# A change to a kernel

A Trainium2 kernel in raw Bass. Each change is traced through the code before it is run; then its result is given, and at the end why.

## The inputs

From the reference program:

~~~python
D_MODEL = 2048
BATCH = 1
SEQ = 128
DEPTH = 2
DEC_BATCH = 1
DEC_SEQ = 128
PAST_LEN = 128
GRID_W = 64
D_MIX = D_MODEL
HEAD_DIM = 128
N_HEADS = (D_MIX // 2) // HEAD_DIM
N_KV_HEADS = 2
GROUP = N_HEADS // N_KV_HEADS
D_ATTN = N_HEADS * HEAD_DIM
D_KV = N_KV_HEADS * HEAD_DIM
ROPE_THETA = 10000.0
Q_BLOCK = 128
D_CONV = D_MIX // 4
CONV_WIDTH = 3
D_RWKV = D_MIX // 4
RWKV_HEAD = 64
RWKV_HEADS = D_RWKV // RWKV_HEAD
DECAY_RANK = 32
A_RANK = 32
GATE_RANK = 96
D_RWKV_IN = 3 * D_RWKV + DECAY_RANK + A_RANK + GATE_RANK
D_IN = D_ATTN + 2 * D_KV + 3 * D_CONV + D_RWKV_IN
SPLIT_IN = [D_ATTN, D_ATTN + D_KV, D_ATTN + 2 * D_KV, D_ATTN + 2 * D_KV + D_CONV,
            D_ATTN + 2 * D_KV + 2 * D_CONV, D_ATTN + 2 * D_KV + 3 * D_CONV]
SPLIT_RWKV = [D_RWKV, 2 * D_RWKV, 3 * D_RWKV, 3 * D_RWKV + DECAY_RANK,
              3 * D_RWKV + DECAY_RANK + A_RANK]
D_FF = -(-(8 * D_MODEL) // (3 * 256)) * 256
N_MOD = 6
EPS = 1e-6
GN_EPS = 64e-5
def setup_inputs(seed: int = 0) -> dict:
    key = jax.random.key(seed)
    ks = jax.random.split(key, 32)
    def nrm(i, shape, scale):
        return jax.random.normal(ks[i], shape, jnp.float32) * scale
    L, D = DEPTH, D_MODEL
    return {
        'x_prompt': nrm(0, (BATCH, SEQ, D), 1.0),
        'x_sample': nrm(1, (DEC_BATCH, DEC_SEQ, D), 1.0),
        'cache_k': nrm(2, (DEC_BATCH, L, PAST_LEN, N_KV_HEADS, HEAD_DIM), 1.0),
        'cache_v': nrm(3, (DEC_BATCH, L, PAST_LEN, N_KV_HEADS, HEAD_DIM), 1.0),
        'state_rwkv': nrm(4, (DEC_BATCH, L, 2, RWKV_HEADS, RWKV_HEAD, RWKV_HEAD), 0.1),
        'c': nrm(5, (DEC_BATCH, D), 1.0),
        'c_ctx': nrm(6, (D,), 1.0),
        'w_ada': nrm(7, (L, D, N_MOD * D), D ** -0.5),
        'b_ada': nrm(8, (L, N_MOD * D), 0.01),
        'norm_g': 1.0 + nrm(9, (L, 4, D), 0.05),
        'w_in': nrm(10, (L, D, D_IN), D ** -0.5),
        'q_norm': 1.0 + nrm(11, (L, HEAD_DIM), 0.05),
        'k_norm': 1.0 + nrm(12, (L, HEAD_DIM), 0.05),
        'conv_w': nrm(13, (L, CONV_WIDTH, D_CONV), CONV_WIDTH ** -0.5),
        'rwkv_mu': 0.5 + nrm(14, (L, D_RWKV_IN), 0.1),
        'rwkv_w0': nrm(15, (L, 2, D_RWKV), 1.0),
        'rwkv_w_up': nrm(16, (L, 2, DECAY_RANK, D_RWKV), 0.1),
        'rwkv_a0': nrm(17, (L, 2, D_RWKV), 0.1),
        'rwkv_a_up': nrm(18, (L, 2, A_RANK, D_RWKV), 0.1),
        'rwkv_g_up': nrm(19, (L, GATE_RANK, D_RWKV), GATE_RANK ** -0.5),
        'rwkv_k_k': 0.85 + nrm(20, (L, D_RWKV), 0.02),
        'rwkv_k_a': 1.0 + nrm(21, (L, D_RWKV), 0.02),
        'rwkv_r_k': nrm(22, (L, RWKV_HEADS, RWKV_HEAD), 0.1),
        'rwkv_ln_g': 1.0 + nrm(23, (L, D_RWKV), 0.05),
        'rwkv_ln_b': nrm(24, (L, D_RWKV), 0.01),
        'w_out': nrm(25, (L, D_MIX, D), D_MIX ** -0.5),
        'w_gate': nrm(26, (L, D, D_FF), D ** -0.5),
        'w_up': nrm(27, (L, D, D_FF), D ** -0.5),
        'w_down': nrm(28, (L, D_FF, D), D_FF ** -0.5),
    }
def setup_inputs(seed=0):
    import zlib
    import numpy as np
    out = dict(_drawn_inputs(seed))
    spreads = {}
    factors = {'state_rwkv': 8.0, 'q_norm': 8.0, 'rwkv_ln_g': 6.694, 'rwkv_ln_b': 54.455}
    for name, (base, spread) in spreads.items():
        noise = np.random.default_rng([zlib.crc32(name.encode()), seed]).standard_normal(out[name].shape)
        drawn = base * np.exp(spread * noise) if base else spread * noise
        out[name] = __import__('jax').numpy.asarray(drawn.astype(out[name].dtype))
    for name, factor in factors.items():
        out[name] = (out[name] * factor).astype(out[name].dtype)
    return out
~~~

## The kernel

This version passes the check below. Parts that the changes do not touch are left out, as marked.

~~~python
from contextlib import ExitStack
import numpy as np
import concourse.bass as bass
from concourse import mybir
F32 = mybir.dt.float32
F32R = mybir.dt.float32r
U32 = mybir.dt.uint32
ALU = mybir.AluOpType
ACT = mybir.ActivationFunctionType
AX = mybir.AxisListType.X
P = 128
LAYERS = 2
D = 2048
KT = D // P
NW = 512
# ... lines 16 to 46 left out
Q_LAYER = Q_FFN + FF_TILES * 6
ADA_EARLY = 8
FFN_CHUNKS = 3 * CPT
C_ID, C_BO, C_BM, C_LV = 0, 128, 256, 384
# ... lines 51 to 58 left out
COL_MU, COL_W0, COL_A0, COL_KK, COL_KA, COL_RK, COL_LG, COL_LB, COL_CV = 0, 14, 22, 30, 34, 38, 42, 46, 50
# ... lines 60 to 62 left out
COLS = COL_B + 6 * KT
VSTEPS, FSTEPS = 68, 27
# ... lines 65 to 97 left out
def hybrid_trunk(nc, A, O):
    ctx = ExitStack()
    with ctx:
# ... lines 101 to 105 left out
        actH = sb("actH", [P, KT, 256], F32R)
        actL = sb("actL", [P, KT, 256], F32R)
# ... lines 108 to 112 left out
        col = sb("col", [P, COLS])
# ... lines 114 to 124 left out
        mixF = sb("mixF", [P, 12, 256])
# ... lines 126 to 128 left out
        bank = [ctx.enter_context(nc.psum_tensor(f"bank{i}", [P, NW], F32)) for i in range(8)]
        ident = con[:, C_ID:C_ID + P]
        blk1 = con[:, C_BO:C_BO + P]
# ... lines 132 to 147 left out
        with ExitStack() as ph:
            uT = sb("uT", [P, 14, 2, 130], F32, ph)
            with ExitStack() as ph2:
# ... lines 151 to 153 left out
                ksq = sb("ksq", [P, 2, P], F32, ph2)
                nrm = sb("nrm", [P, 2, P], F32, ph2)
# ... lines 156 to 162 left out
                E1 = sb("E1", [P, 2, 2, 129], F32, ph2)
                E2 = sb("E2", [P, 2, 2, 129], F32, ph2)
                amid = sb("amid", [P, 8], F32, ph2)
                kd = sb("kd", [P, 2, 2, P], F32, ph2)
                KR = sb("KR", [P, 2, 2, 2, P], F32, ph2)
                be = sb("be", [P, 2, 2, P], F32, ph2)
                ga = sb("ga", [P, 2, 2, P], F32, ph2)
# ... lines 170 to 173 left out
                rows3 = sb("rows3", [P, 2, NW], F32, ph2)
# ... lines 175 to 195 left out
        bg0 = kd
        CT = tmp3[:].rearrange("p n g t -> p (n g t)")[:, 0:8 * HALF].rearrange("p (d s t) -> p d s t", d=2, s=4)
        U = ga[:].rearrange("p d g t -> p (d g t)").rearrange("p (d s t) -> p d s t", d=2, s=4)
        Rs = sa_[:, 2:4].rearrange("p d g t -> p (d g) t")
        SA = be[:].rearrange("p d g t -> p (d g) t")
# ... lines 201 to 217 left out
        rr_v, rp_T = sem("rr_v"), sem("rp_T")
# ... lines 219 to 225 left out
        u_T, u_a, u_v, mix_hi = sem("u_T"), sem("u_a"), sem("u_v"), sem("mix_hi")
# ... lines 227 to 231 left out
        rw_bo, rw_bon, rw_bg, rw_bgT, rw_bgs = sem("rw_bo"), sem("rw_bon"), sem("rw_bg"), sem("rw_bgT"), sem("rw_bgs")
        rw_mA = sem("rw_mA")
        rw_bv, rw_lo = sem("rw_bv"), sem("rw_lo")
        rw_R, rw_Rs, rw_SA, rw_SAs = sem("rw_R"), sem("rw_Rs"), sem("rw_SA"), sem("rw_SAs")
        lv_X0, lv_C, lv_U, lv_Us, lv_XM, lv_X = (sem(n) for n in ("lv_X0", "lv_C", "lv_U", "lv_Us", "lv_XM", "lv_X"))
# ... lines 237 to 261 left out
        class Steps:
# ... lines 263 to 266 left out
            def mark(self, ins):
                ins.then_inc(self.s, 1)
                self.n += 1
            def sync(self):
                self.eng.wait_ge(self.s, self.base + self.n)
            def step(self, ins):
                self.mark(ins)
                self.sync()
            def end(self):
# ... lines 276 to 278 left out
        def col1(c):
            return col[:, c:c + 1]
        def dyn(ap, start, size):
            return ap[:, bass.ds(start, size)]
        block = ctx.enter_context(nc.Block())
        @block.sync
        def _(sp):
# ... lines 286 to 293 left out
            def load_tile(q, w, n0, width=NW):
                for c in range(CPT):
                    load(q, c, w[:, 2 * c:2 * c + 2, bass.ds(n0, width)], width)
            def load_down(q, w, j):
                for c in range(2 * OUT_TILES):
                    n0 = (c // 2) * NW
                    load(q, c, w[:, bass.ds(j * 4 + 2 * (c % 2), 2), n0:n0 + NW])
# ... lines 301 to 337 left out
        def _(act):
# ... lines 339 to 344 left out
            def tile_done(q):
                act.wait_ge(chunk_used, q * 4 + (CPT + SLOTS))
            def evac(q, out, b, width=NW):
                tile_done(q)
# ... lines 349 to 352 left out
            def norm(it, tf, sh):
                act.wait_ge(nt_m, it + 1)
                for b in range(8):
# ... lines 356 to 368 left out
                    act.activation(actH[:, 4 * kq:4 * kq + 4, g * P:(g + 1) * P],
                                   tf[:, b % 2].rearrange("p (k t) -> p k t", k=4), ACT.Copy).then_inc(nt_hi, 1)
            def parameters(l, part):
# ... lines 372 to 375 left out
                if part == 0:
# ... lines 377 to 382 left out
                if part == 1:
                    for c, name in ((COL_KK, "rwkv_k_k"), (COL_KA, "rwkv_k_a"), (COL_LG, "rwkv_ln_g"), (COL_LB, "rwkv_ln_b")):
                        put(prm[c:c + 4, 0, :], row(A[name][l]))
                if part == 2:
                    put(prm[COL_RK:COL_RK + 4, 0, :], A["rwkv_r_k"][l].rearrange("(r a) b -> r (a b)", a=2))
# ... lines 388 to 390 left out
                if part == 3:
# ... lines 392 to 396 left out
                if part == 4:
# ... lines 398 to 444 left out
            def heads_out(l, g):
                act.wait_ge(at_O, (l * 2 + g) * 2 + 1)
                act.activation(mixF[:, 0:4, g * P:(g + 1) * P], bank[6][:].rearrange("p (h t) -> p h t", h=4),
# ... lines 448 to 461 left out
            def rwkv(l):
# ... lines 463 to 465 left out
                for f in range(FT):
                    it = kept(act, l * FT + f)
                    qa = kept(act, l * Q_LAYER + Q_ADA2 + f * 8)
                    act.activation(wS[:], wla[:, :, bass.ds(f * P, P)], ACT.Copy)
                    act.activation(gS[:], wg[:, bass.ds(f * P, P)], ACT.Copy).then_inc(rw_stage, 1)
                    act.wait_ge(rw_lo, it + 1)
                    act.wait_ge(rw_lr, it + 1)
                    for d in range(2):
                        e = act.activation(sig[d], bank[1][:, d * 256:(d + 1) * 256], ACT.Sigmoid,
                                           bias=dyn(col, f + (COL_W0 + 4 * d), 1))
                    e.then_inc(rw_sig, 1)
                    for d in range(2):
                        e = act.activation(aa[d], bank[2][:, d * 256:(d + 1) * 256], ACT.Sigmoid,
                                           bias=dyn(col, f + (COL_A0 + 4 * d), 1))
                    e.then_inc(rw_aa, 1)
                    act.wait_ge(rw_ns, it + 1)
                    act.activation(ksq[:], nrm[:], ACT.Sqrt).then_inc(rw_rs, 1)
                    act.wait_ge(rw_VS, it + 1)
                    act.activation(Vt[:], bank[3][:, 0:256].rearrange("p (g c) -> p g c", g=2), ACT.Copy).then_inc(rw_Vt, 1)
                    act.wait_ge(rw_c, it + 1)
                    for d in range(2):
                        for g in range(2):
                            n = 2 * d + g
                            act.activation(E1[:, d, g], cs[:, d, g], ACT.Exp, bias=amid[:, n:n + 1], scale=-ALPHA)
                            e = act.activation(E2[:, d, g], cs[:, d, g], ACT.Exp, bias=amid[:, 4 + n:5 + n], scale=ALPHA)
                    e.then_inc(rw_E, 1)
                    part = bass.ds(f * 3, 3)
                    act.activation(actH[:, part], mixF[:, part], ACT.Copy).then_inc(mix_hi, 1)
                    act.wait_ge(rw_R, it + 1)
                    act.activation(Rs, bank[6][:].rearrange("p (n i) -> p n i", n=4), ACT.Copy).then_inc(rw_Rs, 1)
                    def levels(n, q, first=False):
                        for w in range(2):
                            for d in range(2):
                                if w or not first:
# ... lines 500 to 506 stand in the diff
                    levels(it * (2 * LEVELS), qa + 2, first=True)
                    for v in range(1, LEVELS // 2):
                        levels(kept(act, it * (2 * LEVELS) + v * 4), kept(act, qa + 2 + v * 2))
                    for half, (done, said) in enumerate(((rw_S1, rw_S1s), (rw_SA, rw_SAs))):
                        act.wait_ge(done, it + 1)
                        for d in range(2):
                            hs = halves[d][half]
                            e = act.activation(SA[hs, 2 * d:2 * d + 2], bank[7][hs, 2 * d * P:(2 * d + 2) * P].rearrange(
                                "p (n i) -> p n i", n=2), ACT.Copy, scale=-1.0)
                        e.then_inc(said, 1)
                    act.wait_ge(rw_ST, it + 1)
                    act.activation(STs[:], bank[1][:, 0:2 * RH].rearrange("p (d j) -> p d j", d=2), ACT.Copy).then_inc(ST_v, 1)
                    act.wait_ge(ST_v, it + 1)
                    for d in range(2):
                        act.dma_start(O["new_rwkv"][0][l][d].rearrange("(f h) i j -> f (h i) j", h=2)[f],
                                      STs[:, d]).then_inc(st_out, 16)
                    if f == FT - 1:
                        hi(l * Q_LAYER + Q_WOUT, 0, 2)
                    act.wait_ge(rw_yc, it + 1)
                    act.activation(yy[1], yy[0], ACT.Square).then_inc(rw_y2, 1)
                    act.wait_ge(rw_vs, it + 1)
                    act.activation(yy[3], yy[2], ACT.Sqrt).then_inc(rw_vr, 1)
                    act.wait_ge(rw_o, it + 1)
                    act.activation(actH[:, bass.ds(f + 12, 1), :], yy[0].unsqueeze(1), ACT.Copy).then_inc(rw_hi, 1)
                    act.wait_ge(st_out, it * 32 + 32)
                    settle(act)
            def ffn(l):
                ql = l * Q_LAYER
                def gate(q, j):
                    tile_done(q)
# ... lines 537 to 584 left out
            for l in range(LAYERS):
                ql = kept(act, l * Q_LAYER)
                squares(xs, x)
                if l == 0:
                    for part in range(5):
                        parameters(l, part)
# ... lines 591 to 643 left out
        def _(pool):
# ... lines 645 to 652 left out
            for l in range(LAYERS):
                pool.wait_ge(sq_in, l * 8 + 2)
                settle(pool)
                pool.tensor_scalar(ms, ss, 1.0 / D, EPS, ALU.mult, ALU.add).then_inc(ms_in, 1)
# ... lines 657 to 677 left out
                for f in range(FT):
                    it = kept(pool, l * FT + f)
                    for h in range(2):
                        hs = slice(RH * h, RH * h + RH)
                        e = pool.tensor_copy(s0bd[hs, :, hs], s0all[hs, :, bass.ds(f, 1), :].rearrange("p d f j -> p (d f) j"))
# ... lines 683 to 702 left out
                    for d in range(2):
                        e = pool.tensor_tensor(X[:, d, :, HALF:P], CT[:, d], unit, ALU.add)
# ... lines 705 to 707 left out
                    for v in range(1, LEVELS):
                        n = kept(pool, it * (2 * LEVELS) + v * 2)
                        for d in range(2):
                            pool.wait_ge(lv_U, n + (d + 1))
                            settle(pool)
                            pool.tensor_tensor(CT[:, d], AC[:, d],
                                               con[:, bass.ds(v * HALF + C_LV, HALF)].unsqueeze(1).broadcast_to([P, 4, HALF]),
# ... lines 715 to 726 left out
        def _(pe):
            def mm(out, a, b, start=True, stop=True):
                return pe.matmul(out, a, b, start=start, stop=stop, skip_group_check=True)
            def gemm(s, banks, width=NW, normed=None, mixed=None):
                for c in range(CPT):
# ... lines 732 to 736 left out
                    for n in range(2):
                        k = 2 * c + n
                        for g in range(2):
                            out = bank[banks[g]][:, 0:width]
                            Hk, Lk = actH[:, k, g * P:(g + 1) * P], actL[:, k, g * P:(g + 1) * P]
                            mm(out, Hk, hiW[:, c % LEAD, n, 0:width], k == 0, False)
                            mm(out, Hk, loW[:, c % SLOTS, n, 0:width], False, False)
                            e = mm(out, Lk, hiW[:, c % LEAD, n, 0:width], False, k == KT - 1)
# ... lines 745 to 748 left out
            def ada_chunks(q, c0, c1, b, k0=None):
                for c in range(c0, c1):
                    pe.wait_ge(raw_full[c % SLOTS], q * 8 + 16 * (c // SLOTS + 1))
                    for n in range(2):
                        k = 2 * c + n if k0 is None else k0 + 2 * (c - c0) + n
                        strip = 32 * (k % 4)
                        e = mm(bank[b][strip:strip + 32, :], csR[:, 2 * k:2 * k + 32], rawW[:, c % SLOTS, n], k < 4, k >= KT - 4)
                    e.then_inc(chunk_used, 1)
            def turn_rows(rows, b):
                for j in range(4):
                    e = mm(bank[b][:, 2 * j:2 * j + 2], rows[:, j * P:(j + 1) * P], con[:, C_SELT:C_SELT + 2])
# ... lines 760 to 767 left out
            def residual(it, part):
                pe.wait_ge(rg_m, it + 1)
                for g in range(2):
                    for n in range(4):
                        for j in range(4):
                            e = mm(bank[4 * g + n][:, j * P:(j + 1) * P],
                                   modT[:, part, 4 * n + j, g:g + 1].broadcast_to([P, P]), ident)
# ... lines 775 to 785 left out
            def win(l, i0, i1):
                sl = l * S_LAYER
                for i in range(i0, i1):
# ... lines 789 to 795 left out
                    for n in range(2):
                        k = 2 * c + n
                        for g in range(2):
                            out = bank[2 * (t % 2) + g][:, 0:width]
                            Hk, Lk = actH[:, k, g * P:(g + 1) * P], actL[:, k, g * P:(g + 1) * P]
                            mm(out, Hk, hiW[:, i % LEAD, n, 0:width], k == 0, False)
                            mm(out, Hk, loW[:, i % SLOTS, n, 0:width], False, False)
                            e = mm(out, Lk, hiW[:, i % LEAD, n, 0:width], False, k == KT - 1)
# ... lines 804 to 824 left out
            def scores(l, g):
# ... lines 826 to 832 left out
                for h in range(NH):
                    e = mm(bank[4 + h // per][:, (h % per) * nk:(h % per) * nk + nk], qT[:, h], kT[:, h // 4, 0:nk])
# ... lines 835 to 844 left out
            def heads_out(l, g):
                it = l * 2 + g
                evacuated(l, 2)
                for v in range(NKV):
                    pe.wait_ge((at_pa, at_pv)[v], it + 1)
                    for k in range(g + 1):
                        V = proj[:, g, D_QK + v * HD:D_QK + (v + 1) * HD] if k == 0 else ctxv[:, v]
                        e = mm(bank[6 + v][:], V, pT[:, k, 4 * v:4 * v + 4].rearrange("p h t -> p (h t)"), k == 0, k == g)
# ... lines 853 to 890 left out
            def rwkv(l):
                pe.wait_ge(u_v, l * 3 + 3)
                settle(pe)
                for f in range(FT):
                    it = kept(pe, l * FT + f)
                    qa = kept(pe, l * Q_LAYER + Q_ADA2 + f * 8)
                    flat = lambda t: t.rearrange("p g t -> p (g t)")
                    ada_chunks(qa, 0, 8, 7)
# ... lines 899 to 901 left out
                    for d in range(2):
                        mm(bank[1][:, d * 256:(d + 1) * 256], wS[0:32, d], flat(xwa[0:32]))
                        mm(bank[2][:, d * 256:(d + 1) * 256], wS[32:64, d], flat(xwa[32:64]))
                    mm(bank[6][:, 0:256], gS[:], flat(xg[:])).then_inc(rw_lr, 1)
                    pe.wait_ge(rw_sq, it + 1)
                    mm(bank[0][:, 0:256], blk1, flat(ksq[:])).then_inc(rw_nrm, 1)
                    pe.wait_ge(rw_v, it + 1)
                    pe.wait_ge(rw_s0, it + 2)
                    for g in range(2):
                        pe.transpose(bank[3][:, g * P:(g + 1) * P], rkv[:, 2, g], ident)
                    for d in range(2):
                        e = pe.transpose(bank[3][:, 256 + d * P:256 + (d + 1) * P], s0bd[:, d], ident)
                    e.then_inc(rw_VS, 1)
                    pe.wait_ge(rr_v, it * 4 + 1)
                    ada_chunks(qa + 2, 0, 6, 7)
                    pe.wait_ge(rw_sig, it + 1)
                    for d in range(2):
                        pe.wait_ge(rw_kr, it * 2 + (d + 1))
                        if d == 1:
                            pe.wait_ge(rw_Vt, it + 1)
                            pe.wait_ge(rw_S0s, it + 1)
                        for m, left in enumerate((be, ga)):
                            if d == 1 and m == 1:
                                pe.wait_ge(rw_mA, it * 2 + 1)
                                settle(pe)
                            for g in range(2):
                                for h in range(2):
                                    hs = slice(RH * h, RH * h + RH)
                                    e = mm(bank[AB_BANK[d][m][h]][:, g * 256:(g + 1) * 256], left[hs, d, g],
                                           KR[hs, d, g].rearrange("p a t -> p (a t)"))
                        e.then_inc(rw_A, 1)
                    ada_chunks(qa + 2, 6, 8, 7)
                    pe.wait_ge(rw_m, it * 2 + 2)
                    for d in range(2):
                        for g in range(2):
                            n = 2 * d + g
                            if g == 1:
                                mm(bank[6][:, n * P:(n + 1) * P], KR[:, d, g, 0], S0s[:, d], True, False)
                            for h in range(2):
# ... lines 941 to 949 stand in the diff
                            for d in range(2):
                                pe.wait_ge(lv_C, n + (2 * w + d + 1))
                                pe.wait_ge(lv_X, n + (2 * w + d + 1))
                                settle(pe)
                                for s in range(4):
                                    for hs in halves[0]:
                                        e = mm(bank[d][hs, s * HALF:(s + 1) * HALF], CT[hs, d, s], X[hs, d, s, 0:HALF])
                                e.then_inc(lv_U, 1)
                            if w == 1 and first:
                                pe.wait_ge(lv_X0, it + 1)
                            for d in range(2):
                                if w == 0 and first:
                                    continue
                                pe.wait_ge(lv_Us, m + (2 * w + d - 1))
                                settle(pe)
                                for s in range(4):
                                    for hs in halves[0]:
                                        out = bank[2 + d][hs, s * P:(s + 1) * P]
                                        mm(out[:, 0:HALF], X[hs, d, s, HALF:P], U[hs, d, s])
                                        e = mm(out[:, HALF:P], U[hs, d, s], X[hs, d, s, HALF:P])
                                e.then_inc(lv_XM, 1)
# ... lines 971 to 983 stand in the diff
                        levels(it * (2 * LEVELS) + v * 4, it * (2 * LEVELS - 2) + v * 4, v, first=v == 0)
                    pe.wait_ge(rw_bgs, it + 1)
                    pe.wait_ge(lv_X, it * (2 * LEVELS) + (2 * LEVELS + 2))
                    for half, (ready, done) in enumerate(((rw_Rs, rw_S1), (rw_R2, rw_SA))):
                        pe.wait_ge(ready, it + 1)
                        settle(pe)
                        for g in range(2):
                            for h in range(2):
                                for d in range(2):
                                    n, hs = 2 * d + g, halves[d][half]
                                    e = mm(bank[7][hs, n * P + h * RH:n * P + (h + 1) * RH], X[hs, d, 2 * g + h, HALF:P],
                                           Rs[hs, n, h * RH:(h + 1) * RH])
                        e.then_inc(done, 1)
                        ada_chunks(qa + 6, 4 * half, 4 * half + 2, 3)
                        if half == 0:
# ... lines 999 to 1004 stand in the diff
                                    for d in range(2):
                                        n, (one, two) = 2 * d + g, halves[d]
                                        e = mm(bank[6][two, n * P + h * RH:n * P + (h + 1) * RH],
                                               AE[one, d, 2 * g + h, two], SA[one, n, h * RH:(h + 1) * RH])
                            e.then_inc(rw_W2, 1)
                            ada_chunks(qa + 6, 2, 4, 3)
                    pe.wait_ge(rw_SAs, it + 1)
                    for g in range(2):
                        if g == 1:
                            mm(bank[0][:, P:256], S0s[:, 0], KR[:, 0, 1, 1], True, False)
                            mm(bank[0][:, P:256], S0s[:, 1], KR[:, 1, 1, 1], False, False)
                        for h in range(2):
                            hs = slice(RH * h, RH * h + RH)
                            for d in range(2):
                                mm(bank[0][hs, g * P:(g + 1) * P], SA[:, 2 * d + g, hs], AE[:, d, 2 * g + h, P:256],
                                   g == 0 and d == 0, False)
                                e = mm(bank[0][hs, g * P:(g + 1) * P], Vt[:, g, hs], BF[:, d, 2 * g + h, P:256], False, d == 1)
                    e.then_inc(rw_Y, 1)
                    for d in range(2):
                        for h in range(2):
                            hs = slice(RH * h, RH * h + RH)
                            mm(bank[1][hs, d * RH:(d + 1) * RH], SA[:, 2 * d, hs], bgt[:, d, 0, hs], True, False)
                            e = mm(bank[1][hs, d * RH:(d + 1) * RH], Vt[:, 0, hs], bgt[:, d, 1, hs], False, True)
                    e.then_inc(rw_ST, 1)
                    ada_chunks(qa + 6, 6, 8, 3)
                    pe.wait_ge(rw_y, it + 1)
                    mm(bank[2][:, 0:256], blkm, yy[0]).then_inc(rw_mean, 1)
                    pe.wait_ge(rw_y2, it + 1)
                    mm(bank[2][:, 256:512], blkm, yy[1]).then_inc(rw_var, 1)
                    pe.wait_ge(rr_v, it * 4 + 4)
                    turn_rows(rows3[:, 1], 5).then_inc(rp_T, 1)
            def ffn(l):
# ... lines 1037 to 1043 left out
                def products(out, H, L, i, slot, first, last):
                    mm(out, H, hiW[:, i[0] % LEAD, i[1]], first, False)
                    mm(out, H, loW[:, slot, i[1]], False, False)
                    return mm(out, L, hiW[:, i[0] % LEAD, i[1]], False, last)
# ... lines 1048 to 1063 left out
                def block_with_ada(j):
                    for i in range(FFN_CHUNKS):
# ... lines 1066 to 1081 left out
                        for m in range(2):
                            for g in range(2):
                                if i < 2 * CPT:
                                    k, H, L, b, last = 2 * (i % CPT) + m, actH, actL, 2 * (i // CPT), KT - 1
# ... lines 1086 to 1177 left out
        def _(dve):
            S = Steps(dve, vsteps, VSTEPS)
            R = Steps(dve, fsteps, FSTEPS)
            TT, TS, STT = dve.tensor_tensor, dve.tensor_scalar, dve.scalar_tensor_tensor
            def lo(s, c0, c1, width=NW):
                for c in range(c0, c1):
                    dve.wait_ge(hi_ready, s * 4 + (c + 1))
                    slot = c % SLOTS
                    TT(loW[:, slot, :, 0:width], rawW[:, slot, :, 0:width], hiW[:, c % LEAD, :, 0:width].bitcast(F32),
                       ALU.subtract).then_inc(lo_ready, 1)
            def tile_done(q):
                dve.wait_ge(chunk_used, q * 4 + (CPT + SLOTS))
            def evac(q, out, b, width=NW):
                tile_done(q)
                dve.tensor_copy(out, bank[b][:, 0:width]).then_inc(evac_v, 1)
            mod = modT[:].rearrange("p m k g -> p (m k g)")
            def ada(q, i, a):
                for t in range(2):
                    qt = q + 2 * t
                    tile_done(qt)
                    dve.tensor_copy(rows1[:, t], bank[2 * t][:]).then_inc(rows_out, 1)
                for t in range(2):
                    dve.wait_ge(ada_post, a + (t + 1))
                    dve.tensor_copy(mod[:, bass.ds(i * 16 + 8 * t, 8)], bank[4 + t][:, 0:8])
            def scaled(it, xs):
                dve.wait_ge(sq_in, it * 4 + 2)
                TS(ms, ss, 1.0 / D, EPS, ALU.mult, ALU.add).then_inc(ms_in, 1)
                dve.wait_ge(rs_in, it * 2 + 1)
                for g in range(2):
                    TS(xs[:, g], x[:, g], rstd[:, g:g + 1], None, ALU.mult).then_inc(xs_in, 1)
            def norm(it, tf, sh, ng):
                bias = lambda p: col[:, COL_B + p * KT:COL_B + (p + 1) * KT].unsqueeze(2).broadcast_to([P, KT, 2])
                S.step(TT(modT[:, sh], modT[:, sh], bias(sh), ALU.add))
                S.step(TT(modT[:, sh + 1], modT[:, sh + 1], bias(sh + 1), ALU.add))
                S.step(TS(modT[:, sh + 1], modT[:, sh + 1], 1.0, None, ALU.add))
                TT(modT[:, sh + 1], modT[:, sh + 1],
                   col[:, COL_NG + ng * KT:COL_NG + (ng + 1) * KT].unsqueeze(2).broadcast_to([P, KT, 2]), ALU.mult).then_inc(nt_m, 1)
                dve.wait_ge(nt_m, it + 1)
                def low(b):
# ... lines 1217 to 1219 left out
                    TT(actL[:, a[0], a[1]], tf[:, b % 2].rearrange("p (k t) -> p k t", k=4),
                       actH[:, a[0], a[1]].bitcast(F32), ALU.subtract).then_inc(nt_lo, 1)
                for b in range(0, 8, 2):
# ... lines 1223 to 1226 left out
                    for j in range(4):
                        k = 4 * kq + j
                        e = TS(tf[:, 0, j * P:(j + 1) * P], bank[4 + b % 4][:, j * P:(j + 1) * P],
                               modT[:, sh + 1, k, 0:1], modT[:, sh, k, 0:1], ALU.mult, ALU.add)
# ... lines 1231 to 1233 left out
            def residual(it, part, ng):
                cols = lambda c: col[:, c:c + KT].unsqueeze(2).broadcast_to([P, KT, 2])
                S.step(TT(modT[:, part], modT[:, part], cols(COL_B + part * KT), ALU.add))
                TT(modT[:, part], modT[:, part], cols(COL_NG + ng * KT), ALU.mult).then_inc(rg_m, 1)
                dve.wait_ge(sq_in, it * 4 + 4)
                TS(ms, ss, 1.0 / D, EPS, ALU.mult, ALU.add).then_inc(ms_in, 1)
                dve.wait_ge(rs_in, it * 2 + 2)
                for g in range(2):
                    for n in range(4):
                        c = slice(n * NW, (n + 1) * NW)
                        dve.wait_ge(rg_T, it * 8 + (4 * g + n + 1))
                        S.mark(STT(xs[:, g, c], o[:, g, c], rstd[:, g:g + 1], bank[4 * g + n][:], ALU.mult, ALU.mult))
                    S.sync()
                    S.mark(TT(x[:, g], x[:, g], xs[:, g], ALU.add))
            def win(l, i0, i1):
                sl = l * S_LAYER
                for i in range(i0, i1):
# ... lines 1251 to 1253 left out
                    TT(loW[:, slot, :, 0:width], rawW[:, slot, :, 0:width], hiW[:, i % LEAD, :, 0:width].bitcast(F32),
                       ALU.subtract).then_inc(lo_ready, 1)
# ... lines 1256 to 1263 left out
            def head_squares(l):
                dve.wait_ge(evac_v, l * (WIN_TILES + OUT_TILES) + 5)
                dve.wait_ge(evac_s, l * (WIN_TILES + OUT_TILES) + 5)
                for g in range(2):
                    S.mark(TT((qc, qs)[g], raw_heads(g), raw_heads(g), ALU.mult))
                win(l, 28, 29)
                S.sync()
                for g in range(2):
                    S.mark(dve.tensor_reduce(qst[:, 64 + 10 * g:74 + 10 * g], (qc, qs)[g], AX, ALU.add))
                S.sync()
                TS(qst[:, 84:104], qst[:, 64:84], 1.0 / HD, EPS, ALU.mult, ALU.add).then_inc(at_ms, 1)
                win(l, 29, 31)
            def head_rows(l, g):
# ... lines 1277 to 1281 left out
                S.step(TT(qk[:], raw_heads(g), per_head(qst[:, 104 + 10 * g:114 + 10 * g], 10, HD), ALU.mult))
            def head_gains(l, g):
                S.mark(TT(qk[:, 0:NH], qk[:, 0:NH], qkw[:, 0:1].broadcast_to([P, NH, HD]), ALU.mult))
                return TT(qk[:, NH:], qk[:, NH:], qkw[:, 1:2].broadcast_to([P, NKV, HD]), ALU.mult)
            def rope_parts(l):
                table = lambda c: con[:, c:c + HD].unsqueeze(1).broadcast_to([P, 10, HD])
                S.mark(TT(qc, qk[:], table(C_COS), ALU.mult))
                for b in range(2):
                    part = lambda t, b: t.rearrange("p h (a b c) -> p h a b c", a=2, b=2)[:, :, :, b]
                    sin = con[:, C_SIN:C_SIN + HD].rearrange("p (a b c) -> p a b c", a=2, b=2)[:, :, b]
                    S.mark(TT(part(qs, b), part(qk[:], 1 - b), sin.unsqueeze(1).broadcast_to([P, 10, 2, 32]), ALU.mult))
            def rope_sum(l):
                S.sync()
                TT(qk[:], qc, qs, ALU.add).then_inc(at_qk, 1)
# ... lines 1296 to 1298 left out
            def maxima(l, g):
                nk = P if g == 0 else 2 * P
                per = NW // nk
                for b in range(NH // per):
                    dve.wait_ge(at_S, l * 6 + 2 * g + (b + 1))
                    S.mark(dve.tensor_reduce(qst[:, 30 + per * b:30 + per * (b + 1)],
                                             bank[4 + b][:].rearrange("p (h s) -> p h s", h=per), AX, ALU.max))
                S.sync()
                TS(qst[:, 40:48], qst[:, 30:38], -SCALE, None, ALU.mult).then_inc(at_mx, 1)
            def sums(l, g):
                nk = P if g == 0 else 2 * P
                dve.wait_ge(at_P, l * 2 + (g + 1))
                S.step(dve.reciprocal(qst[:, 56:64], qst[:, 48:56]))
# ... lines 1312 to 1317 left out
            def heads_out(l, g):
                dve.wait_ge(at_O, (l * 2 + g) * 2 + 2)
                dve.tensor_copy(mixF[:, 4:8, g * P:(g + 1) * P],
                                bank[7][:].rearrange("p (h t) -> p h t", h=4)).then_inc(at_ov, 1)
            def conv(l):
# ... lines 1323 to 1329 left out
                for f in range(4):
                    S.mark(TS(cv[:, f], mT[:, f, :, 0:128], col1(COL_CV + f), None, ALU.mult))
                win(l, 54, 55)
                for w in (1, 2):
                    S.sync()
                    for f in range(4):
                        S.mark(STT(cv[:, f], mT[:, f, :, w:w + 128], col1(COL_CV + 4 * w + f), cv[:, f], ALU.mult, ALU.add))
                    win(l, 54 + w, 55 + w)
                S.sync()
                for g in range(2):
                    dve.wait_ge(cv_T, l * 6 + (5 + g))
                    TT(mixF[:, 8:12, g * P:(g + 1) * P], cv[:, :, g], bank[4 + g][:].rearrange("p (f t) -> p f t", f=4),
# ... lines 1342 to 1346 left out
            def rwkv(l):
# ... lines 1348 to 1351 left out
                for n, (k, w, out) in enumerate(lr):
                    S.mark(TT(tmp3[0:w, n], uT[0:w, k, :, 0:128], uT[0:w, k, :, 2:130], ALU.add))
                S.sync()
                for n, (k, w, out) in enumerate(lr):
                    S.mark(TS(tmp3[0:w, n], tmp3[0:w, n], muh[0:w, k:k + 1], None, ALU.mult))
                S.sync()
                for n, (k, w, out) in enumerate(lr):
                    e = STT(out[:], uT[0:w, k, :, 1:129], omu[0:w, k:k + 1], tmp3[0:w, n], ALU.mult, ALU.add)
# ... lines 1360 to 1362 left out
                flat = lambda t: t.rearrange("p g t -> p (g t)")
                for f in range(FT):
                    it = kept(dve, l * FT + f)
                    qa = kept(dve, l * Q_LAYER + Q_ADA2 + f * 8)
                    R.start(it)
                    for n in range(3):
                        a = uT[:, bass.ds(f + 4 * n, 1)]
                        R.mark(TT(tmp3[:, n:n + 1], a[:, :, :, 0:128], a[:, :, :, 2:130], ALU.add))
                    R.sync()
                    for n in range(3):
                        R.mark(TS(tmp3[:, n], tmp3[:, n], dyn(muh, f + 4 * n, 1), None, ALU.mult))
                    R.sync()
                    for n in range(3):
                        a = uT[:, bass.ds(f + 4 * n, 1), :, 1:129].rearrange("p f g t -> p (f g) t")
                        e = STT(rkv[:, n], a, dyn(omu, f + 4 * n, 1), tmp3[:, n], ALU.mult, ALU.add)
                    e.then_inc(rw_v, 1)
                    dve.wait_ge(rw_v, it + 1)
                    r_, k_, v_ = (rkv[:, n] for n in range(3))
                    R.step(TS(kk[:], k_, dyn(col, f + COL_KK, 1), None, ALU.mult))
                    TT(ksq[:], kk[:], kk[:], ALU.mult).then_inc(rw_sq, 1)
                    tile_done(qa)
                    dve.tensor_copy(rows3[:, 0], bank[7][:]).then_inc(rr_v, 1)
                    R.mark(dve.memset(cs[:, :, :, 0:1], 0.0))
                    dve.wait_ge(rw_sig, it + 1)
                    for d in range(2):
                        for g in range(2):
                            R.mark(dve.tensor_tensor_scan(cs[:, d, g, 1:129], ones, sig[d][:, g * P:(g + 1) * P], 0.0,
                                                          ALU.mult, ALU.add))
                    dve.wait_ge(rw_nrm, it + 1)
                    TS(flat(nrm[:]), bank[0][:, 0:256], KK_EPS, None, ALU.add).then_inc(rw_ns, 1)
                    R.sync()
                    mid = cs[:, :, :, 64:65].rearrange("p d g o -> p d (g o)")
                    TS(amid[:, 0:4].rearrange("p (d g) -> p d g", d=2), mid, ALPHA, None, ALU.mult)
                    TS(amid[:, 4:8].rearrange("p (d g) -> p d g", d=2), mid, -ALPHA, None, ALU.mult).then_inc(rw_c, 1)
                    dve.wait_ge(rw_aa, it + 1)
                    for d in range(2):
                        R.mark(TS(flat(kd[:, d]), aa[d], dyn(col, f + COL_KA, 1), dyn(oka, f, 1), ALU.mult, ALU.add))
                    R.mark(dve.tensor_copy(flat(gT[:]), bank[6][:, 0:256]))
                    R.sync()
                    for d in range(2):
                        R.mark(TT(kd[:, d], kd[:, d], k_, ALU.mult))
                    dve.wait_ge(rw_rs, it + 1)
                    R.step(dve.reciprocal(ksq[:], ksq[:]))
                    R.step(TT(kk[:], kk[:], ksq[:], ALU.mult))
                    for d in range(2):
                        R.mark(TT(flat(be[:, d]), flat(kk[:]), aa[d], ALU.mult))
                    R.sync()
                    dve.wait_ge(rw_E, it + 1)
                    for d in range(2):
                        Ei, Ex, Ev = ((E1[:, d, :, 1:129], E1[:, d, :, 0:128], E2[:, d, :, 1:129]) if d == 0 else
                                      (E2[:, d, :, 0:128], E2[:, d, :, 1:129], E1[:, d, :, 0:128]))
                        TT(KR[:, d, :, 0], kk[:], Ex, ALU.mult)
                        TT(KR[:, d, :, 1], r_, Ei, ALU.mult)
                        TT(ga[:, d], kd[:, d], Ev, ALU.mult)
                        TT(be[:, d], be[:, d], Ev, ALU.mult).then_inc(rw_kr, 1)
                    dve.wait_ge(rw_Vt, it + 1)
# ... lines 1419 to 1424 stand in the diff
                            dve.wait_ge(ab_z, l + 1)
                        mask = con[:, C_TRI + d * 256:C_TRI + (d + 1) * 256].bitcast(U32).unsqueeze(1).broadcast_to([P, 2, 256])
                        settle(dve)
                        for m, (dst, done) in enumerate(((AE, rw_mA), (BF, rw_m))):
                            for h in range(2):
# ... lines 1430 to 1449 stand in the diff
                                if w == 0 and first:
                                    dve.wait_ge(lv_U, n + (d + 3))
                                    TT(X[:, d, :, 0:HALF], X[:, d, :, 0:HALF],
                                       bank[d][:, 0:4 * HALF].rearrange("p (s t) -> p s t", s=4), ALU.add).then_inc(lv_X, 1)
                                else:
# ... lines 1455 to 1460 stand in the diff
                    for v in range(LEVELS // 2):
                        levels(it * (2 * LEVELS) + v * 4, it * (2 * LEVELS - 2) + v * 4, v, first=v == 0)
                    tile_done(qa + 4)
                    dve.tensor_copy(rows3[:, 0], bank[4][:]).then_inc(rr_v, 1)
                    dve.wait_ge(rw_W2, it + 1)
                    for d in range(2):
                        two = halves[d][1]
                        e = TT(Rs[two, 2 * d:2 * d + 2], Rs[two, 2 * d:2 * d + 2],
                               bank[6][two, 2 * d * P:(2 * d + 2) * P].rearrange("p (n i) -> p n i", n=2), ALU.add)
                    e.then_inc(rw_R2, 1)
                    dve.wait_ge(rp_T, it * 4 + 3)
                    dve.tensor_copy(mod[:, bass.ds(f * 32 + 80, 8)], bank[5][:, 0:8])
                    y0, y1, y2, y3 = yy
                    dve.wait_ge(rw_Y, it + 1)
                    dve.tensor_copy(y0, bank[0][:, 0:256]).then_inc(rw_y, 1)
                    dve.wait_ge(rw_y, it + 1)
                    dve.wait_ge(rw_mean, it + 1)
                    TT(y0, y0, bank[2][:, 0:256], ALU.subtract).then_inc(rw_yc, 1)
                    tile_done(qa + 6)
                    dve.tensor_copy(rows3[:, 1], bank[3][:]).then_inc(rr_v, 1)
                    if f == FT - 1:
                        lo(l * S_LAYER + S_WOUT, 0, 2)
                    dve.wait_ge(rw_yc, it + 1)
                    dve.wait_ge(rw_var, it + 1)
                    TS(y2, bank[2][:, 256:512], GN_EPS, None, ALU.add).then_inc(rw_vs, 1)
                    dve.wait_ge(rw_vr, it + 1)
                    R.step(dve.reciprocal(y3, y3))
                    R.step(TT(y0, y0, y3, ALU.mult))
                    R.step(TS(y0, y0, dyn(col, f + COL_LG, 1), dyn(col, f + COL_LB, 1), ALU.mult, ALU.add))
                    R.step(TT(y0, y0, flat(nrm[:]), ALU.add))
                    TT(y0, y0, flat(gT[:]), ALU.mult).then_inc(rw_o, 1)
                    dve.wait_ge(rw_hi, it + 1)
                    TT(actL[:, bass.ds(f + 12, 1)], y0.unsqueeze(1), actH[:, bass.ds(f + 12, 1)].bitcast(F32),
                       ALU.subtract).then_inc(rw_lo, 1)
                    dve.wait_ge(rp_T, it * 4 + 4)
                    dve.tensor_copy(mod[:, bass.ds(f * 32 + 88, 8)], bank[5][:, 0:8])
                    R.end()
            def ffn(l):
                ql = l * Q_LAYER
                sl = l * S_LAYER
                def gate(q):
                    tile_done(q)
# ... lines 1503 to 1506 left out
                def up(q, j):
                    tile_done(q)
# ... lines 1509 to 1512 left out
                def turned(j):
                    for g in range(2):
                        dve.wait_ge(ff_hi, l * (2 * FF_TILES) + (j * 2 + (g + 1)))
                        TT(ffL[:, :, g * P:(g + 1) * P], bank[4 + g][:].rearrange("p (k t) -> p k t", k=4),
                           ffH[:, :, g * P:(g + 1) * P].bitcast(F32), ALU.subtract).then_inc(ff_lo, 1)
                def add_down(n):
                    for g in range(2):
                        out = o[:, g, n * NW:(n + 1) * NW]
                        e = TT(out, out, bank[(0 if n % 2 == 0 else 4) + g][:], ALU.add)
# ... lines 1522 to 1530 left out
                def low(j, i0, i1):
                    for i in range(i0, i1):
                        slot = place(l, j, i) % SLOTS
                        dve.wait_ge(hi_ready, (sl + S_FFN - 2 + 6 * j) * 4 + (i + 1))
                        TT(loW[:, slot], rawW[:, slot], hiW[:, i % LEAD].bitcast(F32), ALU.subtract).then_inc(lo_ready, 1)
# ... lines 1536 to 1596 left out
            for l in range(LAYERS):
# ... lines 1598 to 1604 left out
                S.step(dve.tensor_copy(col[:], bank[1][:, 0:COLS]))
                S.mark(TS(muh[:], col[:, COL_MU:COL_MU + 14], 0.5, None, ALU.mult))
                S.mark(TS(omu[:], col[:, COL_MU:COL_MU + 14], -1.0, 1.0, ALU.mult, ALU.add))
                S.step(TS(oka[:], col[:, COL_KA:COL_KA + 4], -1.0, 1.0, ALU.mult, ALU.add))
# ... lines 1609 to 1623 left out
                S.step(head_gains(l, 1))
# ... lines 1625 to 1672 left out
                S.end()
# ... lines 1674 to 1692 left out
~~~

## The check

Each version is built for the chip and then run in the instruction-level simulator with its race detector on. The run must end, and the outputs must be finite and agree with the reference within bounds. A version can fail by a data race, a semaphore race, a deadlock, NaN or inf, wrong values, a read of memory that it has not written, or a refusal by the build. The simulator fills memory that was never written with NaN and refuses most reads of bytes that still belong to an earlier tile.

## Change 1, to the kernel above

~~~diff
--- before.py
+++ after.py
@@ -500,7 +500,7 @@
                                     act.wait_ge(lv_U, n + (2 * w + d + 3))
                                     act.activation(U[:, d], bank[d][:, 0:4 * HALF].rearrange("p (s t) -> p s t", s=4),
                                                    ACT.Copy).then_inc(lv_Us, 1)
-                            if w == 0 and first:
+                            if w == 1 and first:
                                 act.wait_ge(rw_bgT, it + 1)
                                 act.activation(bgt, bank[7][:].rearrange("p (d n j) -> p d n j", d=2, n=2),
                                                ACT.Copy).then_inc(rw_bgs, 1)
@@ -941,9 +941,6 @@
                                 e = mm(bank[6][:, n * P + h * RH:n * P + (h + 1) * RH], BF[:, d, 2 * g + h, 0:P],
                                        Vt[:, g, h * RH:(h + 1) * RH], g == 0, True)
                     e.then_inc(rw_R, 1)
-                    pe.wait_ge(rw_bo, it + 1)
-                    mm(bank[3][:, 0:256], blk1, flat(nrm[:])).then_inc(rw_bon, 1)
-                    pe.wait_ge(rw_bv, it + 1)
                     settle(pe)
                     def levels(n, m, v, first=False):
                         for w in range(2):
@@ -971,13 +968,16 @@
                             if w == 0 and v < 2:
                                 pe.wait_ge(rr_v, it * 4 + v + 1)
                                 turn_rows(rows3[:, v], 5).then_inc(rp_T, 1)
-                            if w == 0 and first:
+                            if w == 1 and first:
                                 pe.wait_ge(rw_bg, it + 1)
                                 pe.wait_ge(rr_v, it * 4 + 2)
                                 for d in range(2):
                                     for k in range(2):
                                         e = pe.transpose(bank[7][:, (2 * d + k) * P:(2 * d + k + 1) * P], bg0[:, d, k], ident)
                                 e.then_inc(rw_bgT, 1)
+                                pe.wait_ge(rw_bo, it + 1)
+                                pe.wait_ge(rw_Rs, it + 1)
+                                mm(bank[6][:, 0:256], blk1, flat(nrm[:])).then_inc(rw_bon, 1)
                             c0 = (0, 1, 2, 3, 4, 6, 8)[2 * v + w]
                             ada_chunks(qa + 4, c0, (0, 1, 2, 3, 4, 6, 8)[2 * v + w + 1], 4)
                     for v in range(LEVELS // 2):
@@ -999,6 +999,7 @@
                             pe.wait_ge(rr_v, it * 4 + 3)
                             turn_rows(rows3[:, 0], 5).then_inc(rp_T, 1)
                             pe.wait_ge(rw_S1s, it + 1)
+                            pe.wait_ge(rw_bv, it + 1)
                             settle(pe)
                             for g in range(2):
                                 for h in range(2):
@@ -1419,6 +1420,9 @@
                     for d, mid in ((0, E2[:, 0, 1, 0:1]), (1, E1[:, 1, 1, 128:129])):
                         e = TS(S0s[:, d], bank[3][:, 256 + d * P:256 + (d + 1) * P], mid, None, ALU.mult)
                     e.then_inc(rw_S0s, 1)
+                    R.mark(TT(nrm[:], kd[:, 0], kd[:, 1], ALU.add))
+                    R.mark(TS(ksq[:], r_, dyn(col, f + COL_RK, 1), None, ALU.mult))
+                    R.sync()
                     for d in range(2):
                         dve.wait_ge(rw_A, it * 2 + (d + 1))
                         if d == 0:
@@ -1430,20 +1434,17 @@
                                 e = dve.copy_predicated(dst[:, d, h:4:2], mask,
                                                         bank[AB_BANK[d][m][h]][:].rearrange("p (g t) -> p g t", g=2))
                             e.then_inc(done, 1)
-                    part = bass.ds(f * 3, 3)
-                    dve.wait_ge(mix_hi, it + 1)
-                    TT(actL[:, part], mixF[:, part], actH[:, part].bitcast(F32), ALU.subtract)
-                    R.mark(TT(nrm[:], kd[:, 0], kd[:, 1], ALU.add))
-                    R.step(TS(ksq[:], r_, dyn(col, f + COL_RK, 1), None, ALU.mult))
-                    TT(nrm[:], nrm[:], ksq[:], ALU.mult).then_inc(rw_bo, 1)
-                    for d, end in ((0, E1[:, 0, 0, 128:129]), (1, E2[:, 1, 0, 0:1])):
-                        TS(bg0[:, d, 0], be[:, d, 0], end, None, ALU.mult)
-                        e = TS(bg0[:, d, 1], ga[:, d, 0], end, None, ALU.mult)
-                    e.then_inc(rw_bg, 1)
-                    dve.wait_ge(rw_bon, it + 1)
-                    TT(flat(nrm[:]), bank[3][:, 0:256], flat(v_), ALU.mult).then_inc(rw_bv, 1)
-                    tile_done(qa + 2)
-                    dve.tensor_copy(rows3[:, 1], bank[7][:]).then_inc(rr_v, 1)
+                    def end_state():
+                        for d, end in ((0, E1[:, 0, 0, 128:129]), (1, E2[:, 1, 0, 0:1])):
+                            TS(bg0[:, d, 0], be[:, d, 0], end, None, ALU.mult)
+                            e = TS(bg0[:, d, 1], ga[:, d, 0], end, None, ALU.mult)
+                        e.then_inc(rw_bg, 1)
+                    def bonus():
+                        TT(nrm[:], nrm[:], ksq[:], ALU.mult).then_inc(rw_bo, 1)
+                    def mixed_low():
+                        part = bass.ds(f * 3, 3)
+                        dve.wait_ge(mix_hi, it + 1)
+                        TT(actL[:, part], mixF[:, part], actH[:, part].bitcast(F32), ALU.subtract)
                     def levels(n, m, v, first=False):
                         for w in range(2):
                             for d in range(2):
@@ -1455,6 +1456,15 @@
                                     dve.wait_ge(lv_XM, m + (2 * w + d - 1))
                                     TT(X[:, d], X[:, d], bank[2 + d][:].rearrange("p (s t) -> p s t", s=4),
                                        ALU.add).then_inc(lv_X, 1)
+                            if w == 0 and first:
+                                end_state()
+                                bonus()
+                                tile_done(qa + 2)
+                                dve.tensor_copy(rows3[:, 1], bank[7][:]).then_inc(rr_v, 1)
+                            if w == 1 and first:
+                                mixed_low()
+                                dve.wait_ge(rw_bon, it + 1)
+                                TT(flat(nrm[:]), bank[6][:, 0:256], flat(v_), ALU.mult).then_inc(rw_bv, 1)
                             if w == 0 and v < 2:
                                 dve.wait_ge(rp_T, it * 4 + v + 1)
                                 dve.tensor_copy(mod[:, bass.ds(f * 32 + v * 8 + 64, 8)], bank[5][:, 0:8])
~~~

### Trace

1. The hunks in order.
 - ACT `levels`: the copy of bank 7 into `bgt` (`rw_bgT`, `rw_bgs`) moves from `w == 0` to `w == 1` of the first pair.
 - PE before `levels`: the `rw_bo` wait, the `blk1` product into bank 3 (`rw_bon`) and the `rw_bv` wait go away.
 - PE in `levels`: the four `bg0` transposes move to `w == 1`. After them come waits on `rw_bo` and `rw_Rs`, and the `blk1` product into bank 6[:, 0:256].
 - PE second half: `rw_bv` is waited for before the `rw_W2` products.
 - DVE after `rw_S0s`: the `nrm` sum and `ksq` scale now run here, two marks and one sync.
 - DVE before `levels`: the `mix_hi` part, `bg0` writes, `rw_bo`, `rw_bv` and the `rows3[:, 1]` copy become helpers or move.
 - DVE in `levels`: after the `w == 0` X adds come `end_state()`, `bonus()` and the rows copy. After the `w == 1` X adds come `mixed_low()` and the `rw_bv` product, now reading bank 6.

2. Early `nrm` and `ksq`. The previous `nrm` is read by ACT's `Sqrt` (`rw_rs`), which DVE has waited for. `ksq` was read by the reciprocal and by `TT(kk[:], kk[:], ksq[:])`, both `R.step`. `kd` was marked, and the later `R.sync()` calls cover it. The count stays at two steps, so `FSTEPS` is unaffected. `bg0 = kd` is overwritten later by `end_state()`, and the new `R.sync()` puts the read of `kd` before that.

3. Bank 3. PE writes bank 2+d at `w == 1`. The earlier contents of bank 3 include V and the states. They are read under `rw_Vt` and `rw_S0s`, and PE waits for both. The deleted bonus use leaves no bonus reader there.

4. Bank 6. `rw_R` products fill it, ACT reads it into `Rs`, and PE now waits for `rw_Rs` before the `blk1` product. DVE reads it under `rw_bon`, and the `rw_W2` products wait for `rw_bv`. The product has start=True over 256 columns of the bank. The old R data is already consumed, and the W2 products follow with start=True. The bank is ordered.

5. Bank 7. The ada tile qa+2 is copied after `tile_done(qa + 2)` with rr_v = it*4+2. PE waits `rr_v, it * 4 + 2` before the transposes. ACT reads under `rw_bgT`, and the S1 products wait for `rw_bgs`. For `rows3[:, 1]`, the previous reader is the last `turn_rows` of the trip before, closed by `rp_T, it * 4 + 4`.

6. Could the new waits form a cycle? At v=0, w=0, PE issues the U products. DVE adds X, then does `end_state`, `bonus` and the rows copy, whose `tile_done(qa + 2)` needs chunks PE used before `levels`. At w=1, PE issues its U and XM products, then waits `rw_bg`, `rr_v`, `rw_bo` and `rw_Rs`, all raised by work that does not need those products. DVE waits lv_XM and then `rw_bon`, which PE gives in the same w. ACT copies U for d=0,1 and then waits `rw_bgT`. PE needs `lv_Us` before that point, and ACT gives it first. No cycle appears.

7. Aliases of what `end_state()` reads. It reads `be[:, d, 0]` and `ga[:, d, 0]`. SA is a view of `be`: ACT writes it only after `rw_S1`, and PE issues those products after `rw_bgs`, hence after `rw_bgT` and `rw_bg`. That half is ordered.
 The other view is `U = ga[:].rearrange("p d g t -> p (d g t)")...(d s t)`. U[:, d] is 4 × 64 = 256 elements, all of `ga[:, d]`, and `ga[:, d, 0]` is its first 128. Is ACT's first write of U after the DVE read `TS(bg0[:, d, 1], ga[:, d, 0], end, ...)`?

8. The chain for f=0, l=0 (it=0, n=0). The first level gives lv_U 3 and 4, since DVE waits `lv_U, n + (d + 3)`. DVE adds into X[:, 0, :, 0:HALF] and raises lv_X to 3, then adds d=1 and raises it to 4. Only after these does it reach `end_state()`, whose completion shows in `rw_bg`.
 PE after level 0: `turn_rows` under rr_v ≥ 1 (given before `rw_A`), then `ada_chunks(qa + 4, 0, 1, 4)` under `raw_full`. The transposes that waited for `rw_bg` are gone from this spot. At w=1, d=0 PE waits lv_C ≥ 3 and lv_X ≥ 3, issues the products and raises lv_U to 5.
 ACT at w=0 of the first pair now does nothing. At w=1, d=0 it waits lv_U ≥ 2+0+3 = 5 and writes `U[:, 0]`, the bytes of `ga[:, 0]`.

9. Does anything in that chain follow `rw_bg`? lv_X = 3 precedes `end_state` in DVE's queue. lv_C for level 1 comes from the pool after `lv_U, n + (d + 1)` with n=2, so 3: a PE event of level 0. ACT's earlier waits (`rw_R`, `mix_hi` work, `rw_c`) precede `end_state` too. In the old order, ACT waited `rw_bgT` at w=0 before any U write and PE waited `rw_bg`, so the read was closed twice. Both are now after the U write. For d=1 the same holds: lv_X = 4 then lv_U = 6 releases the write of `ga[:, 1]`, while DVE still has four TS instructions of `end_state` to run. Strict FIFO on DVE orders the X add before the TS. It does not put the TS before another engine's write.

10. Could an unseen line close it? ACT's level lines are printed whole. Pool lines 705-707 and 715-726 are left out; the printed pool wait there is `lv_U`, and no printed line ties them to `rw_bg`. The other way, PE may be delayed by chunk loads and the TS may finish first in time, but that is timing, not an order. If the write wins, bg0 takes U values and the new state goes wrong.

11. Later trips (it=1..7) repeat the same pattern, with n = it*12. `mixed_low()` still waits `mix_hi` and its actL part is not read before `w_out`. `bonus()` reads synced operands.

12. Weighing. Banks 3, 6 and 7 and the semaphore order look sound. The one fault is that ACT's first U write overlaps DVE's read of `ga[:, d, 0]` with no semaphore between them, present on every trip. A race detector should report it ahead of any wrong value. The forecast is a data race.

Verdict before the run: it fails with a data race (chance of passing: 7 in 100).

### Result

The version failed with a data race.

~~~text
RaceCondition: Single-core race (core 0)
WRITE(ga) without proper synchronization with prior op READ(ga) which is DVE instruction #253, but this WRITE is only synchronized with DVE instructions through #250.
Prior Instruction I-22020 : DVE TensorScalarPtr out=[dt.float32@kd_set+128:[[512, 128], [1, 128]]] in=[dt.float32@ga_set:[[512, 128], [1, 128]], dt.float32@E1_set+128:[[516, 128], [1, 1]]] op0=AluOpType.mult reverse0=False op1=AluOpType.bypass reverse1=False apply_transpose=False is_tensor_scalar_addr=False is_scalar_tensor_tensor=False is_tensor_tensor_scan=False negate_second_output=False 
Current Instruction I-2238 : ACT Activation wait:S[lv_U]>=5 out=[dt.float32@ga_set:[[512, 128], [1, 256]]] in=[dt.float32@bank0_set:[[512, 128], [1, 256]], 0, 1, 0] func=ActivationFunctionType.Copy  update:S[lv_Us]++1
~~~

## Trying a fix

Steps 7 to 9 found it. DVE #253 is `end_state`'s first read of `ga`; ACT's `U[:, 0]` write at `lv_U` >= 5 is ordered only through #250, the add raising `lv_X` to 3. ACT must wait for `rw_bg`, which covers both directions, before its first U write.

~~~diff
--- before.py
+++ after.py
@@ -496,4 +496,6 @@
                     def levels(n, q, first=False):
                         for w in range(2):
+                            if w == 1 and first:
+                                act.wait_ge(rw_bg, it + 1)
                             for d in range(2):
                                 if w or not first:
~~~

`rw_bg` rises on the last scale of `end_state`, so both `ga` reads precede both U writes. DVE reaches it after level 0's X adds, which need no U copy from ACT, so no cycle forms. The semaphore count is unchanged, and only DVE raises it. The remaining risk is a second fault behind the first: a left-out alias of `bgt`, E1 or E2, or the new use of bank 6. The printed orders there hold, so a pass is likely. Chance of passing: 86 in 100.

The patched version passed the check.

The run confirms that with `rw_bg` awaited before the first U write the check finds no race and no deadlock; the version was not run on a chip. The patch cures the fault and keeps the moved work. The wait asks for slightly more than the fault needs: ACT's d=0 copy also waits for the two d=1 scales, whose bytes it does not write. The count of 3 tied to #250 rests on a starting count of `lv_X` set in left-out lines.

## Why change 1 failed

The deciding rule is that engines are ordered only by semaphores, as the Trainium skill's big-picture page says: a write through a view must wait for the last read of the same bytes by another engine. Before the change PE's `rw_bv` wait ahead of `levels`, its `rw_bg` wait and ACT's `rw_bgT` wait supplied that order. A chip has the same missing order. If ACT wins, `bg0` takes U values and the new state is wrong; how often was not run.

The trace in hindsight. The forecast was right, and for the real cause. Step 7 found the alias, and steps 8 and 9 decided the case, which the message confirms. One count falls short: step 9 says that the old order closed the read twice, but PE's `rw_bv` wait before `levels` and the X adds, then behind the `bg0` writes in DVE's queue, closed it as well; the change took these away too, so the conclusion stands. Step 8's values, `lv_X` at 3 and 4 and `lv_U` at 5 after the w=1 products, rest on starting counts of 2 set in left-out lines; the printed waits and the message's `lv_U>=5` agree with them. Step 10 left the Pool lines open, and the result settles that nothing there orders the pair. The pass of the patched version agrees in the simulator with steps 3 to 6 on the banks and on the absence of a cycle.

To carry over. When a read is moved later, list every view of the bytes it reads, and check that the next write by another engine through each view is still ordered after that read, by one semaphore or by a chain of them. Do the same when the waits that preceded the write are moved later or removed.
